# A change to a kernel

A Trainium2 kernel in raw Bass. Each change is traced through the code before it is run; then its result is given, and at the end why.

## The inputs

From the reference program:

~~~python
D_MODEL = 1024
BATCH = 1
SEQ = 256
DEPTH = 2
N_MEM = 256
HEAD_DIM = 64
MIX_WIDTH = D_MODEL
MEM_HEADS = 4
MEM_WIDTH = MEM_HEADS * HEAD_DIM
MAIN_WIDTH = MIX_WIDTH - MEM_WIDTH
SB_HEADS = MAIN_WIDTH // HEAD_DIM
CONV_WIDTH = 3
D_FF = -(-8 * D_MODEL // (3 * 256)) * 256
N_A_LAYERS = DEPTH // 2
N_B_LAYERS = DEPTH - N_A_LAYERS
BLOCK_Q = 128
EPS = 1e-6
DEPTH_2 = 1
GRID_W = 64
CTX_LEN = 256
N_MOD = 6
SGU_WIDTH = 1024
SGU_CHUNK = 128
SGU_GROUPS = 8
SGU_GROUP_DIM = SGU_WIDTH // SGU_GROUPS
GLA_HEADS = 4
GLA_KEY_DIM = D_MODEL // 2
GLA_VAL_DIM = D_MODEL
GLA_HEAD_K = GLA_KEY_DIM // GLA_HEADS
GLA_HEAD_V = GLA_VAL_DIM // GLA_HEADS
GLA_RANK = 16
GLA_GATE_NORMALIZER = 16.0
GLA_CHUNK = 64
D_FF_2 = 2816
CONV_K = 3
IN_SPLITS = (SGU_WIDTH, SGU_WIDTH, GLA_KEY_DIM, GLA_VAL_DIM, D_MODEL, D_MODEL, GLA_KEY_DIM, GLA_VAL_DIM, 2 * GLA_RANK)
D_IN = sum(IN_SPLITS)
OFF_KVG = sum(IN_SPLITS[:6])
_drawn_inputs = setup_inputs
def setup_inputs(seed=0):
    out = dict(first_inputs(seed))
    for name, value in second_inputs(seed + 1).items():
        if name != "x":
            out[name + "_2"] = value
    return out
def setup_inputs(seed=0):
    import zlib
    import numpy as np
    out = dict(_drawn_inputs(seed))
    spreads = {}
    factors = {'kv_norm': 17.176,
     'ffn_norm': 3.302,
     'mem_norm': 8.0,
     'final_norm': 2.761,
     'ctx_2': 3.027,
     'c_ctx_2': 4.365,
     'b_ada_2': 5.273,
     'sgu_ln_g_2': 26.73,
     'sgu_ln_b_2': 200.0,
     'sgu_b_2': 13.506,
     'gla_w2_2': 3.039,
     'gla_b2_2': 8.0,
     'gla_norm_g_2': 15.176,
     'ffn_conv_b_2': 64.0,
     'norm2_g_2': 5.302}
    for name, (base, spread) in spreads.items():
        noise = np.random.default_rng([zlib.crc32(name.encode()), seed]).standard_normal(out[name].shape)
        drawn = base * np.exp(spread * noise) if base else spread * noise
        out[name] = __import__('jax').numpy.asarray(drawn.astype(out[name].dtype))
    for name, factor in factors.items():
        out[name] = (out[name] * factor).astype(out[name].dtype)
    return out
~~~

## The kernel

This version passes the check below. Parts that the changes do not touch are left out, as marked.

~~~python
from contextlib import ExitStack, contextmanager
import numpy as np
import concourse.bass as bass
from concourse import mybir
P = 128
D = 1024
KC = D // P
T = 256
TT = T // P
FF = 2816
FC = FF // P
HD = 64
MAIN = 768
MC = MAIN // P
SBH = MAIN // HD
MEMH = 4
NMOD = 48
GH = 4
GCH = 64
GN = T // GCH
ROWS, COLS = 4, 64
RANK = 16
EPS = 1e-6
RING = 4
# ... lines 25 to 27 left out
ACT = mybir.ActivationFunctionType
ALU = mybir.AluOpType
AX = mybir.AxisListType.X
EN = mybir.EngineType
ENGINES = [EN.PE, EN.Activation, EN.DVE, EN.Pool, EN.SP]
FFN_SLOTS = 3 * FC
N_SLOTS = (2 * (2 + 2) + 20 + KC + FFN_SLOTS + 12 + KC + KC + FFN_SLOTS + NMOD + 13
           + 8 + 8 + 1 + 4 + 4 + 8 + 8 + 8 + 8 + 3 * KC + FFN_SLOTS)
VEC_PARTS = [("mem_norm", 8), ("mix0", 8), ("mix1", 8), ("kv", 8), ("ffn0", 8), ("ffn1", 8), ("final", 8),
             ("norm1", 8), ("norm2", 8), ("final2", 8), ("conv", 3 * MC), ("b_ada", NMOD),
             ("gla_b2", 2 * GH), ("gla_g", 8), ("fconv", 9 * FC), ("fconv_b", FC), ("c", 16)]
VEC_AT, VEC_N = {}, 0
for _name, _n in VEC_PARTS:
    VEC_AT[_name] = VEC_N
    VEC_N += _n
class Mark:
    def __init__(self, counter, n, loop):
        self.counter, self.n, self.loop = counter, n, loop
    def value(self):
        if self.loop is None:
            return self.n
        per = self.loop.per.get(self.counter, 0)
        if self.loop.open:
            return self.n + self.loop.i * per
        return self.n + (self.loop.count - 1) * per
class Counter:
    def __init__(self, sem):
        self.sem, self.n, self.loop = sem, 0, None
    def after(self, instruction):
        instruction.then_inc(self.sem, 1)
        self.n += 1
        return Mark(self, self.n, self.loop)
    def last(self):
        return Mark(self, self.n, self.loop)
class Loop:
    def __init__(self, i, count, per):
        self.i, self.count, self.per, self.open = i, count, per, True
def wait(engine, *marks):
    for m in marks:
        if m is not None:
            engine.wait_ge(m.counter.sem, m.value())
def build(nc, stream, vec, xT, memT, ctxT, sq_consts, masks, scan_mask, sgu_bc, sgu_wT, gla_w2, out):
    pe, act, dve, pool, sp = nc.tensor, nc.scalar, nc.vector, nc.gpsimd, nc.sync
    with ExitStack() as ctx:
        def sb(name, shape, dt=F32):
            return ctx.enter_context(nc.sbuf_tensor(name, shape, dt))
        def sem(name):
            return ctx.enter_context(nc.semaphore(name))
# ... lines 76 to 78 left out
        X = sb("X", [P, KC, T])
        H = (sb("H_hi", [P, KC, T], F32R), sb("H_lo", [P, KC, T], F32R))
        Y = (sb("Y_hi", [P, KC, T], F32R), sb("Y_lo", [P, KC, T], F32R))
        SQ = sb("SQ", [P, KC, T])
        RS = sb("RS", [P, 2, T])
        G = (sb("G_hi", [P, T], F32R), sb("G_lo", [P, T], F32R))
        GF = sb("GF", [P, 2, T])
# ... lines 86 to 88 left out
        V = sb("V", [P, VEC_N])
        MOD = sb("MOD", [P, NMOD, 2])
        GS = sb("GS", [P, 3, KC])
        CW = sb("CW", [P, KC, P], F32R)
        ROWS4 = sb("ROWS4", [4, 512])
        EPS_COL = sb("EPS_COL", [P, 1])[:]
        CSF = sb("CSF", [P, KC, 2])
        small = sb("small", [P, 64])
        W2 = sb("W2", [P, 512])
        LR = sb("LR", [P, T])
        ARENA = sb("ARENA", [P, 24832])
        def area(at, *shape):
            n = int(np.prod(shape))
            assert at + n <= 24832
            v = ARENA[:, at:at + n]
            if len(shape) == 1:
                return v
            names = "abc"[:len(shape)]
            return v.rearrange(f"p ({' '.join(names)}) -> p {' '.join(names)}",
                               **{names[i]: shape[i] for i in range(1, len(shape))})
        PS = ctx.enter_context(nc.psum_tensor("PS", [P, 8, 512], F32))
        loaded = [sem(f"loaded{r}") for r in range(RING)]
        s_mem, s_x, s_first, s_second = sem("mem_load"), sem("x_load"), sem("first_loads"), sem("second_loads")
        s_late = sem("late_loads")
        s_out = sem("stored")
        hi, lo, used = Counter(sem("split_hi")), Counter(sem("split_lo")), Counter(sem("slot_used"))
        cP, cA, cD, cG = (Counter(sem(f"{e}_steps")) for e in ("pe", "act", "dve", "pool"))
        counters = [hi, lo, used, cP, cA, cD, cG]
        @contextmanager
        def loop(count, slots, act_steps, dve_steps, pool_steps=0):
# ... lines 119 to 132 left out
        def refill():
            n = hi.n
            if n >= N_SLOTS:
                return
            r, this = n % RING, hi.loop
            step = 0 if this is None else this.i * this.per[hi]
            if n >= RING:
                sp.wait_ge(lo.sem, step + (n - RING + 1))
            sp.dma_start(raw[r][:], stream[n] if this is None else
                         stream[bass.ds(step + n, 1)].rearrange("a p n -> (a p) n")).then_inc(loaded[r], 16)
            act.wait_ge(loaded[r], (0 if this is None else this.i * (16 * this.per[hi] // RING))
                        + 16 * (n // RING + 1))
            if n >= RING:
                act.wait_ge(used.sem, step + (n - RING + 1))
            m = hi.after(act.activation(w_hi[r][:], raw[r][:], ACT.Copy))
            wait(dve, m)
            lo.after(dve.tensor_tensor(w_lo[r][:], raw[r][:], w_hi[r][:], ALU.subtract))
        def slot():
            n = used.n
            pe.wait_ge(lo.sem, n + 1 + (0 if used.loop is None else used.loop.i * used.loop.per[used]))
            return n % RING
        free = {b: [] for b in range(8)}
        def claim(*banks):
            for b in banks:
                wait(pe, *free[b])
                free[b] = []
        def emptied(banks, *marks):
            for b in banks:
                free[b] = list(marks)
        def mm3(o, wh, wl, xh, xl, start, stop):
            pe.matmul(o, wh, xh, start=start, stop=False, skip_group_check=True)
            pe.matmul(o, wh, xl, start=False, stop=False, skip_group_check=True)
            return pe.matmul(o, wl, xh, start=False, stop=stop, skip_group_check=True)
        def mm(o, w, x, start=True, stop=True):
            return pe.matmul(o, w, x, start=start, stop=stop, skip_group_check=True)
        def tall_slot(o, h, ready=()):
            r = slot()
            for k in range(KC):
                if ready:
                    wait(pe, ready[k])
                w = slice(k * P, (k + 1) * P)
                last = mm3(o, w_hi[r][:, w], w_lo[r][:, w], h[0][:, k], h[1][:, k], k == 0, k == KC - 1)
            return used.after(last)
        def wide_slot(outs, h, width, part):
            r = slot()
            per = D // width
            for kk in range(per):
                k = part * per + kk
                w = slice(kk * width, (kk + 1) * width)
                for t, o in enumerate(outs):
                    tk = slice(t * P, (t + 1) * P)
                    mm(o, h[0][:, k, tk], w_hi[r][:, w], k == 0, False)
                    mm(o, h[1][:, k, tk], w_hi[r][:, w], False, False)
                    last = mm(o, h[0][:, k, tk], w_lo[r][:, w], False, k == KC - 1)
            return used.after(last)
        def gain(name, c):
            at = VEC_AT[name] + c
            return V[:, at:at + 1]
        def fence(*engines):
            for e in engines:
                wait(e, cA.last(), cD.last(), cG.last())
        def run(tasks):
            while tasks:
                try:
                    next(tasks[0])
                    return
                except StopIteration:
                    tasks.pop(0)
        def finish(tasks):
            while tasks:
                run(tasks)
        def project(count, h, evac, bg=None, ready=(), bg_steps=1, then=None):
            def one(i, straight):
                b = used.n % RING
                if straight:
                    claim(b)
                m = tall_slot(PS[:, b, 0:T], h, ready if straight and i == 0 else ())
                marks = evac(i, PS[:, b, 0:T], m)
                if straight:
                    emptied([b], *marks)
                if then and i == count - 1:
                    then(i)
                refill()
                if then and i != count - 1:
                    then(i)
            k0 = 0
            if count >= 2 * RING and bg is None and not ready and then is None:
                claim(0, 1, 2, 3)
                k0 = count // RING * RING
                with loop(count // RING, RING, *[RING * s for s in evac.steps]) as i:
                    for k in range(RING):
                        one(i * RING + k, False)
                emptied(range(4), cA.last(), cD.last())
            for k in range(k0, count):
                one(k, True)
                for _ in range(bg_steps):
                    run(bg)
        def project_tokens(width, h, dst, banks, bg=None, bg_steps=1):
            claim(*banks)
            for part in range(KC * width // D):
                m = wide_slot([PS[:, b, 0:width] for b in banks], h, width, part)
                if part == KC * width // D - 1:
                    wait(act, m)
                    m = cA.after(act.activation(dst, PS[:, banks[0]:banks[1] + 1, 0:width], ACT.Copy))
                    emptied(banks, m)
                refill()
                for _ in range(bg_steps):
                    run(bg)
            return m
        def at_chunk(buf, i):
            if type(i) is int:
                return buf[:, i]
            return buf[:, bass.ds(i, 1)].rearrange("p a t -> p (a t)")
        def copy_out(buf, before=None):
            def evac(i, o, m):
                wait(act, m, before)
                return [cA.after(act.activation(at_chunk(buf, i), o, ACT.Copy))]
            evac.steps = (1, 0)
            return evac
        def split(src, dst, ready, shift=None, low=None):
            wait(act, ready)
            if shift is None:
                a = cA.after(act.activation(dst[0], src, ACT.Copy))
                if low is not None:
                    wait(pool, a, ready)
                    return cG.after(pool.tensor_tensor(dst[1], src, dst[0], ALU.subtract))
                wait(dve, a, ready)
                return cD.after(dve.tensor_tensor(dst[1], src, dst[0], ALU.subtract))
            a = cA.after(act.activation(dst[0], src, ACT.Identity, bias=shift))
            wait(dve, a, ready)
            return cD.after(dve.scalar_tensor_tensor(dst[1], src, shift, dst[0], ALU.add, ALU.subtract))
        def power(dst, src, scale, m):
            wait(act, m)
            m = cA.after(act.activation(dst, src, ACT.Ln, bias=EPS_COL, scale=scale))
            wait(act, m)
            return cA.after(act.activation(dst, dst, ACT.Exp, scale=-0.5))
        def squares(src, ready, at=SQ):
            marks = []
            for c in range(0, KC, 2):
                wait(act, *(ready[c:c + 2] if type(ready) is list else [ready]))
                m = cA.after(act.activation(at[:, c:c + 2], src[:, c:c + 2], ACT.Square))
                marks += [m, m]
            return marks
        def sum_squares(marks, b=4, at=SQ):
            claim(b)
            for k in range(KC):
                wait(pe, marks[k])
                last = mm(PS[:, b, 0:T], ONES, at[:, k], k == 0, k == KC - 1)
            return cP.after(last)
        def inverse_rms(m, dst, b=4):
            m = power(dst, PS[:, b, 0:T], 1.0 / D, m)
            emptied([b], m)
            return m
        def apply_norm(src, g, rs, m_rs, dst, shift=None, via=SQ):
            wait(dve, m_rs)
            marks, outs = [], []
            for c in range(KC + 1):
                if c < KC:
                    marks.append(cD.after(dve.scalar_tensor_tensor(via[:, c], src[:, c], g(c), rs,
                                                                   ALU.mult, ALU.mult)))
                if c:
                    k = c - 1
                    outs.append(split(via[:, k], (dst[0][:, k], dst[1][:, k]), marks[k], shift and shift(k),
                                      low="pool" if shift is None and k % 2 else None))
                yield
            return outs
        def whole(task, refills=0):
            left = KC + 1 - refills
            while True:
                left -= 1
                if refills and -refills <= left < 0:
                    refill()
                try:
                    next(task)
                except StopIteration as e:
                    return e.value
        def silu_set():
            act.preload_act_table(ACT.Silu)
        def exp_set():
            act.preload_act_table_set("natural_log_exp_and_others")
        MEM = area(0, KC, T)
        n_second = 0
        sp.dma_start(V[:], vec).then_inc(s_first, 16)
        sp.dma_start(MEM, memT).then_inc(s_mem, 16)
        sp.dma_start(consts[:], sq_consts).then_inc(s_first, 16)
        for dst, src in ((mask_sb[:], masks), (scan_m[:], scan_mask), (W2[0:RANK, :], gla_w2[0]),
                         (W2[32:32 + RANK, :], gla_w2[1])):
            pool.dma_start(dst, src).then_inc(s_second, 16)
            n_second += 16
        IDENT, ONES, TRI, SEL = consts[:, 0], consts[:, 1], consts[:, 2], consts[0:4, 3, 0:2]
# ... lines 323 to 331 left out
        exp_set()
        act.wait_ge(s_mem, 16)
        sq = squares(MEM, None)
        for _ in range(RING):
            refill()
        sp.dma_start(X[:], xT).then_inc(s_x, 16)
        def modulation(g, rows=2, cols=3, held=False):
            claim(rows)
            wait(pe, m_cw)
            for part in range(4):
                r = slot()
                for kk in range(2):
                    k = part * 2 + kk
                    w = slice(kk * 512, (kk + 1) * 512)
                    mm(PS[:, rows, :], CW[:, k], w_hi[r][:, w], k == 0, False)
                    last = mm(PS[:, rows, :], CW[:, k], w_lo[r][:, w], False, k == KC - 1)
                m = used.after(last)
                if not held:
                    refill()
            wait(act, m)
            if mod_read:
                wait(act, mod_read[-1])
            m = cA.after(act.activation(ROWS4[0:4, :], PS[0:4, rows, :], ACT.Copy))
            emptied([rows], m)
            def turn():
                claim(cols)
                wait(pe, m)
                for i in range(4):
                    last = mm(PS[:, cols, 2 * i:2 * i + 2], ROWS4[0:4, i * P:(i + 1) * P], SEL, i == 0, True)
                t = cP.after(last)
                mod_read.append(t)
                wait(dve, t)
                at = VEC_AT["b_ada"] + 4 * g
                d = cD.after(dve.tensor_tensor(
                    MOD[:, 4 * g:4 * g + 4], PS[:, cols, 0:8].rearrange("p (c b) -> p c b", b=2),
                    V[:, at:at + 4].unsqueeze(2).to_broadcast([P, 4, 2]), ALU.add))
                emptied([cols], d)
            return turn
        mod_read = []
        KM = [area(19712 + 512 * l, 2, T) for l in range(2)]
        VM = [area(20736 + 512 * l, TT, 256) for l in range(2)]
        s = sum_squares(sq)
        m_rs = inverse_rms(s, RS[:, 0])
        turn = modulation(0, rows=0, cols=1)
        turn()
        dve.wait_ge(s_mem, 16)
        pool.wait_ge(s_mem, 16)
        mem_ready = apply_norm(MEM, lambda c: gain("mem_norm", c), RS[:, 0], m_rs, Y)
        mem_ready = whole(mem_ready)
        turn = modulation(1, rows=2, cols=3)
        def first_norm():
            nonlocal h_ready
            wait(act, cD.last(), cG.last())
            act.wait_ge(s_x, 16)
            dve.wait_ge(s_x, 16)
            sq = squares(X, None)
            yield
            s = sum_squares(sq, 5)
            yield
            m_rs = inverse_rms(s, RS[:, 1], 5)
            yield
            h_ready = yield from apply_norm(X, lambda c: gain("mix0", c), RS[:, 1], m_rs, H)
        h_ready = None
        bg = [first_norm()]
        for l in range(2):
            project(2, Y, copy_out(KM[l]), bg, mem_ready if l == 0 else (), bg_steps=2)
            if l == 0:
                turn()
            m_vm = project_tokens(256, Y, VM[l], (6, 7), bg, bg_steps=2)
        finish(bg)
        def memory_attention(q, l, EX, PT, ready, bs, os, dst):
            wait(pe, ready)
            claim(*bs)
            for h in range(MEMH):
                c, o = h // 2, HD * (h % 2)
                for t in range(TT):
                    last = mm(PS[:, bs[h], t * T:(t + 1) * T], q[o:o + HD, c, t * P:(t + 1) * P],
                              KM[l][o:o + HD, c, :])
            m = cP.after(last)
            mx, nmx, sm, rc = (small[:, 8 * i:8 * i + 8] for i in range(4))
            yield
            scores = PS[:, bs[0]:bs[3] + 1, :].rearrange("p h (t m) -> p h t m", t=TT)
            wait(dve, m, cD.last())
            m = cD.after(dve.tensor_reduce(mx.rearrange("p (h t) -> p h t", h=4), scores, AX, ALU.max))
            wait(dve, m)
            m = cD.after(dve.tensor_scalar(nmx, mx, -HD ** -0.5, None, ALU.mult))
            yield
            wait(act, m)
            for h in range(MEMH):
                for t in range(TT):
                    i = 2 * h + t
                    m = cA.after(act.activation(EX[:, i], PS[:, bs[h], t * T:(t + 1) * T], ACT.Exp,
                                                bias=nmx[:, i:i + 1], scale=HD ** -0.5,
                                                accum_out=sm[:, i:i + 1]))
                yield
            emptied(bs, m)
            wait(dve, m)
            m = cD.after(dve.reciprocal(rc, sm))
            wait(dve, m)
            for i in range(8):
                m = cD.after(dve.tensor_scalar(EX[:, i], EX[:, i], rc[:, i:i + 1], None, ALU.mult))
                if i % 4 == 3:
                    yield
            wait(pe, m)
            claim(*bs)
            pts = []
            for h in range(MEMH):
                for mt in range(TT):
                    for t in range(TT):
                        last = pe.transpose(PS[:, bs[h], mt * T + t * P:mt * T + (t + 1) * P],
                                            EX[:, 2 * h + t, mt * P:(mt + 1) * P], IDENT)
                m = cP.after(last)
                wait(act, m)
                pts.append(cA.after(act.activation(PT[:, h], PS[:, bs[h]], ACT.Copy)))
                yield
            emptied(bs, pts[-1])
            claim(*os)
            for h in range(MEMH):
                wait(pe, pts[h])
                c, o = h // 2, HD * (h % 2)
                for mt in range(TT):
                    last = mm(PS[o:o + HD, os[c], 0:T], VM[l][:, mt, h * HD:(h + 1) * HD],
                              PT[:, h, mt * T:(mt + 1) * T], mt == 0, mt == 1)
                if h % 2:
                    m = cP.after(last)
                    yield
                    m = split(PS[:, os[c], 0:T], (dst[0][:, MC + c], dst[1][:, MC + c]), m)
                    emptied([os[c]], m)
                    y_ready[MC + c] = m
            yield
        y_ready = [None] * KC
        def down(ready, first=False, final=False):
            r = slot()
            wait(pe, ready)
            for c in range(KC):
                w = slice(c * P, (c + 1) * P)
                last = mm3(PS[:, 4 + c // 2, (c % 2) * T:(c % 2 + 1) * T], w_hi[r][:, w], w_lo[r][:, w],
                           G[0][:], G[1][:], first and c % 2 == 0, final)
            return used.after(last)
        def hidden(d, after_down=None):
            wait(act, after_down)
            split(GF[:, 1], (G[0][:], G[1][:]), d)
        JB = 4
        def ffn(pair, ready, steps, last_loops=0, bg=None):
            claim(0, 1, 2, 3)
            before = cD.last()
            hidden(pair(0, 0, before, ready))
            run(bg)
            claim(4, 5, 6, 7)
            before = cD.last()
            hidden(pair(1, 1, before, ()), down(before, first=True))
            refill()
            run(bg)
            loops = (FC - 2) // JB - last_loops
            with loop(loops, 3 * JB, JB * steps[0], JB * steps[1], JB * steps[2]) as i:
                for k in range(JB):
                    before = cD.last()
                    hidden(pair(i * JB + (2 + k), k % 2, before, ()), down(before))
                    refill()
            for j in range(2 + JB * loops, FC):
                before = cD.last()
                hidden(pair(j, j % 2, before, ()), down(before))
                refill()
            m = down(cD.last(), final=True)
            emptied(range(4), cA.last(), cD.last())
            refill()
            return m
        def swiglu_pair(j, parity, before, ready):
            gb, ub = 2 * parity, 2 * parity + 1
            m = tall_slot(PS[:, gb, 0:T], H, ready)
            wait(act, m, before)
            a = cA.after(act.activation(GF[:, 0], PS[:, gb, 0:T], ACT.Silu))
            refill()
            m = tall_slot(PS[:, ub, 0:T], H)
            wait(dve, m, a, before)
            d = cD.after(dve.tensor_tensor(GF[:, 1], PS[:, ub, 0:T], GF[:, 0], ALU.mult))
            refill()
            return d
        def add_down(m, scale=None):
            marks = []
            wait(dve, m)
# ... lines 513 to 525 left out
        class Residual:
            def __init__(self, scale=None):
                self.scale = scale
            def __call__(self, i, o, m):
                wait(dve, m)
                if self.scale is None:
                    d = cD.after(dve.tensor_tensor(X[:, i], o, X[:, i], ALU.add))
                else:
                    d = cD.after(dve.scalar_tensor_tensor(X[:, i], o, self.scale(i), X[:, i],
                                                          ALU.mult, ALU.add))
                self.added = d
                return [d]
            def square(self, i):
                wait(act, self.added)
                a = cA.after(act.activation(SQ[:, i], X[:, i], ACT.Square))
                wait(pool, a)
                if i:
                    wait(pool, self.sum)
                    a = cG.after(pool.tensor_tensor(SQ[:, 0], SQ[:, 0], SQ[:, i], ALU.add))
                self.sum = a
        def output_projection(y, ready, scale=None):
            fence(act)
            res = Residual(scale)
            project(KC, y, res, [], ready, then=res.square)
            claim(4)
            wait(pe, res.sum)
            return cP.after(mm(PS[:, 4, 0:T], ONES, SQ[:, 0]))
        QP = area(0, 2, T)
        CG = area(1024, MC, T)
        CU = area(5120, MC, T + 2)
        CV = area(6784, MC, T)
        m_pad = cD.after(dve.memset(CU[:, :, 0:2], 0.0))
        conv_ready = [None] * MC
        def tap3(t, c):
            at = VEC_AT["conv"] + t * MC + c
            return V[:, at:at + 1]
        def conv_input(i, o, m):
            wait(dve, m, c_ready[i])
            d = cD.after(dve.tensor_tensor(CU[:, i, 2:T + 2], o, CG[:, i], ALU.mult))
            cu_ready.append(d)
            return [d]
        def conv_taps(i):
            d = cu_ready[i]
            wait(act, d, m_pad)
            a = cA.after(act.activation(CV[:, i], CU[:, i, 0:T], ACT.Copy, scale=tap3(0, i)))
            wait(dve, a, d)
            for t in (1, 2):
                d = cD.after(dve.scalar_tensor_tensor(CV[:, i], CU[:, i, t:t + T], tap3(t, i), CV[:, i],
                                                      ALU.mult, ALU.add))
                if t == 1:
                    wait(dve, d)
            conv_ready[i] = d
        c_ready, cu_ready, gated = [], [], []
        def keep_c(i, o, m):
            wait(act, m)
            c_ready.append(cA.after(act.activation(CG[:, i], o, ACT.Copy)))
            return [c_ready[-1]]
        def gate_b(i, o, m):
            wait(dve, m, conv_ready[i])
            gated.append(cD.after(dve.tensor_tensor(CV[:, i], o, CV[:, i], ALU.mult)))
            return [gated[i]]
        def gated_split(i):
            y_ready[i] = split(CV[:, i], (Y[0][:, i], Y[1][:, i]), gated[i])
        fence(act)
        project(2, H, copy_out(QP), None, h_ready)
        bg = [memory_attention(QP, 0, area(8448, 8, T), area(10496, 4, 512), cA.last(),
                               (4, 5, 6, 7), (4, 5), Y)]
        project(MC, H, keep_c, bg)
        project(MC, H, conv_input, bg, then=conv_taps)
        project(MC, H, gate_b, bg, then=gated_split)
        finish(bg)
        s = output_projection(Y, y_ready)
        m_rs = inverse_rms(s, RS[:, 0])
        turn = modulation(2)
        ready = whole(apply_norm(X, lambda c: gain("ffn0", c), RS[:, 0], m_rs, H))
        silu_set()
        m = ffn(swiglu_pair, ready, (2, 2, 0))
        exp_set()
        KS = area(21760, MC, T)
        VS = area(23296, TT, MAIN)
        QB1 = area(0, KC, T)
        NB = 3 * P
        HG = 2
        NG = SBH // HG
        IN_FLIGHT = 3
        ZS = area(2048, IN_FLIGHT * HG, NB)
        LN = area(4352, IN_FLIGHT * HG, NB)
        AM = area(6656, SBH, NB)
        FMASK = area(11264, P)
        causal = mask_sb[:, 0]
        turn()
        fence(pool)
        pool.wait_ge(s_second, n_second)
        m_am = cG.after(pool.memset(AM.bitcast(U32), 0))
        m_fm = cG.after(pool.tensor_copy(FMASK, causal))
        x_ready = add_down(m)
        sq = squares(X, x_ready)
        turn = modulation(3)
        s = sum_squares(sq)
        m_rs = inverse_rms(s, RS[:, 0])
        turn()
        turn = modulation(4)
        h_ready = whole(apply_norm(X, lambda c: gain("mix1", c), RS[:, 0], m_rs, H))
        def kv_norm():
            nonlocal kv_ready
            fence(dve)
            kv_ready = yield from apply_norm(X, lambda c: gain("kv", c), RS[:, 0], m_rs, Y)
        turn()
        fence(act)
        kv_ready = None
        bg = [kv_norm()]
        project(2, H, copy_out(QB1[:, MC:KC]), bg, h_ready, bg_steps=2)
        bg.append(memory_attention(QB1[:, MC:KC], 1, area(11392, 8, T), area(13440, 4, 512), cA.last(),
                                   (4, 5, 6, 7), (4, 5), H))
        project(MC, H, copy_out(QB1), bg, bg_steps=2)
        m_q = cA.last()
        def in_flight(g):
            g = g % IN_FLIGHT
            return slice(g * HG, (g + 1) * HG)
# ... lines 645 to 722 left out
        def stick_output():
            for c in range(MC):
                b = 4 + c // 2
                if c % 2 == 0:
                    claim(b)
                wait(pe, am[c * 2 // HG])
                for i in range(2):
                    h, o = 2 * c + i, HD * i
                    ot = PS[o:o + HD, b, (c % 2) * T:(c % 2 + 1) * T]
                    mm(ot, VS[:, 0, h * HD:(h + 1) * HD], AM[:, h, 0:T], c % 2 == 0, False)
                    last = mm(ot[:, P:T], VS[:, 1, h * HD:(h + 1) * HD], AM[:, h, T:NB], False, True)
                m = cP.after(last)
                if c % 2:
                    y = (H[0][:, c - 1:c + 1], H[1][:, c - 1:c + 1])
                    m = split(PS[:, b].rearrange("p (c t) -> p c t", c=2), y, m)
                    emptied([b], m)
                    y_ready[c - 1] = y_ready[c] = m
                yield
        k_marks = []
        def keep_k(i, o, m):
            wait(act, m)
            k_marks.append(cA.after(act.activation(KS[:, i], o, ACT.Copy)))
            return [k_marks[-1]]
# ... lines 746 to 748 left out
        project(MC, Y, keep_k, bg, kv_ready, bg_steps=2)
        project_tokens(512, Y, VS[:, :, 0:512], (0, 1), bg, 2)
        m_v = project_tokens(256, Y, VS[:, :, 512:768], (2, 3), bg, 2)
        finish(bg)
        wait(pe, m_v)
        bg = [stick_output()]
        finish(bg)
        CTX = area(4096, KC, T)
        n_late = 0
        fence(act)
        BC = area(20736, 3, D)
        WS = area(23808, KC, P)
        for dst, src in ((CTX, ctxT), (BC, sgu_bc), (WS, sgu_wT)):
            act.dma_start(dst, src).then_inc(s_late, 16)
            n_late += 16
        s = output_projection(H, y_ready)
        m_rs = inverse_rms(s, RS[:, 0])
        turn = modulation(5)
        ready = whole(apply_norm(X, lambda c: gain("ffn1", c), RS[:, 0], m_rs, H))
        turn()
        SH1, SC1, G1, SH2, SC2, G2 = (lambda c, b=0, k=k: MOD[:, 8 * k + c, b:b + 1] for k in range(6))
        def scaled_gain(i, k, b, name):
            at = VEC_AT[name]
            wait(dve, cD.last())
            return cD.after(dve.scalar_tensor_tensor(GS[:, i], MOD[:, 8 * k:8 * k + 8, b], 1.0,
                                                     V[:, at:at + 8], ALU.add, ALU.mult))
        scaled_gain(0, 1, 1, "norm1")
        m_gs = scaled_gain(1, 1, 0, "norm1")
        CSQ = area(6144, KC, T)
        for e in (act, dve):
            e.wait_ge(s_late, n_late)
        wait(act, m_gs)
        sq = squares(CTX, None, CSQ)
        s = sum_squares(sq, 5, CSQ)
        m_rs = inverse_rms(s, RS[:, 1], 5)
        wait(dve, m_gs)
        ctx_ready = whole(apply_norm(CTX, lambda c: GS[:, 0, c:c + 1], RS[:, 1], m_rs, Y,
                                     lambda c: SH1(c, 1), CSQ))
        silu_set()
        m_down = ffn(swiglu_pair, ready, (2, 2, 0))
        exp_set()
        UB, VSB = area(0, KC, T), area(2048, TT, D)
        RB, GA = area(4096, KC, T), area(6144, KC, T)
        GB = area(8192, KC, T)
        KB, QB, VB = area(10240, GH, T), area(11264, GH, T), area(12288, TT, D)
        QD = area(14336, 2, GH, T)
        KI, KD = area(0, 2, GH, T), area(2048, 2, GH, T)
        CKI, CKD = area(6144, 2, GH, T), area(8192, 2, GH, T)
        ST = [area(at, 2 * GH, 256) for at in (16384, 18432, 0, 10240)]
        SC = KD
        LA = SQ[:].rearrange("p (d h) t -> p d h t", d=2)
        KDT = SQ[:].rearrange("p c (a t) -> p (c a) t", a=2)
        def flat(ap):
            return ap.rearrange("p h t -> p (h t)")
        def lr_out(i, o, m):
            wait(act, m)
            return [cA.after(act.activation(LR[:], o, ACT.Copy))]
        def values(h, bg, steps=1):
            project_tokens(512, h, VB[:, :, 0:512], (0, 1), bg, steps)
            return project_tokens(512, h, VB[:, :, 512:1024], (2, 3), bg, steps)
        def block1_end():
# ... lines 810 to 816 left out
            m_rs = inverse_rms(s, RS[:, 0])
            wait(dve, m_rs)
            marks = []
            for c in range(KC):
# ... lines 821 to 831 left out
        bg = [block1_end()]
        run(bg)
        project(1, Y, lr_out, bg, bg_steps=2)
        m_lr = cA.last()
        project(GH, Y, copy_out(KB), bg, bg_steps=2)
# ... lines 837 to 927 left out
        bg = [context_states()]
# ... lines 929 to 932 left out
        finish(bg)
        def spatial_gating():
            fence(act)
            fence(dve)
            m = cA.after(act.activation(VSB[:, 0], VSB[:, 0], ACT.Gelu))
            m = cA.after(act.activation(VSB[:, 1], VSB[:, 1], ACT.Gelu))
            yield
            mu = cA.after(act.activation(UB[:, 0:4], UB[:, 0:4], ACT.Gelu))
            mu = cA.after(act.activation(UB[:, 4:8], UB[:, 4:8], ACT.Gelu))
            exp_set()
            wait(dve, m)
            st = small[:, 0:24].rearrange("p (t a s) -> p t a s", t=2, a=2)
            mv = small[:, 24:28].rearrange("p (t a) -> p t a", t=2)
# ... lines 946 to 956 left out
            for t in range(TT):
# ... lines 958 to 960 left out
                m = cD.after(dve.tensor_tensor(VSB[:, t], VSB[:, t], BC[:, 0], ALU.mult))
                yield
                wait(dve, m)
                m = cD.after(dve.tensor_tensor(VSB[:, t], VSB[:, t], BC[:, 1], ALU.add))
                yield
            wait(pe, m)
            pe.wait_ge(s_late, n_late)
            for c in range(KC):
                b = 4 + c // 2
                if c % 2 == 0:
                    claim(b)
                for t in range(TT):
                    last = mm(PS[:, b, (c % 2) * T + t * P:(c % 2) * T + (t + 1) * P],
# ... lines 974 to 992 left out
        bg = [spatial_gating()]
# ... lines 994 to 1001 left out
        DEC = small[:, 32:64].rearrange("p (d h n) -> p d h n", d=2, h=GH)
        def linear_attention():
# ... lines 1004 to 1044 left out
            SCF = SC.rearrange("p d h (t c) -> p d (h t) c", t=TT)
# ... lines 1046 to 1141 left out
        def ob_split(hh):
            two = slice(2 * hh, 2 * hh + 2)
            m = split(SQ[:, two], (H[0][:, two], H[1][:, two]), obs[hh])
            ob_ready.extend([m, m])
        states, obs, ob_ready, silu_r, head_bank = [None], [], [], [], 3
        def branch_a(i, o, m):
            wait(dve, m, sg)
            return [cD.after(dve.tensor_tensor(GA[:, i], o, GA[:, i], ALU.mult))]
        bg = [linear_attention()]
# ... lines 1151 to 1158 left out
            m = cD.after(dve.scalar_tensor_tensor(RB[:, c], RB[:, c], gain("gla_g", c), GB[:, c],
                                                  ALU.mult, ALU.mult))
        silu_r.append(m)
        wait(act, m)
        project(KC, H, copy_out(GB), bg)
        m_gb = cA.last()
        project(KC, Y, branch_a, bg, y_ready)
        m_a = cD.last()
        finish(bg)
        turn = modulation(6)
        wait(act, m_gb)
        sgb = cA.after(act.activation(GB, GB, ACT.Sigmoid))
        exp_set()
        turn()
        def branch_b(i, o, m):
            wait(dve, m, sgb)
            d = cD.after(dve.tensor_tensor(GB[:, i], o, GB[:, i], ALU.mult))
            wait(dve, d, m_a)
            e = cD.after(dve.tensor_tensor(GB[:, i], GA[:, i], GB[:, i], ALU.add))
            merged.append(e)
            return [d]
        def merged_split(i):
            y_ready[i] = split(GB[:, i], (Y[0][:, i], Y[1][:, i]), merged[i])
        merged = []
        project(KC, H, branch_b, [], ob_ready, then=merged_split)
        s = output_projection(Y, y_ready, scale=lambda c: G1(c))
        m_rs = inverse_rms(s, RS[:, 0])
        for g in (7, 8, 9):
            turn = modulation(g)
            turn()
        scaled_gain(2, 4, 0, "norm2")
        wait(dve, cD.last())
        wait(act, cD.last())
        ready = whole(apply_norm(X, lambda c: GS[:, 2, c:c + 1], RS[:, 0], m_rs, H, lambda c: SH2(c)))
        for g in (10, 11):
            turn = modulation(g)
            turn()
        IMG = area(0, ROWS + 2, COLS + 2)
        ACC = area(512, 2, ROWS, COLS)
        fence(dve)
        cD.after(dve.memset(IMG, 0.0))
        act.preload_act_table(ACT.Gelu)
        def column(name, j):
            at = VEC_AT[name]
            return V[:, at + j:at + j + 1] if type(j) is int else V[:, bass.ds(j + at, 1)]
        def tap(t, j):
            return column("fconv", j + t * FC)
# ... lines 1206 to 1237 left out
        m_rs = inverse_rms(s, RS[:, 0])
        wait(dve, m_rs)
        OUT = area(0, KC, T)
        for c in range(KC):
            m = cD.after(dve.scalar_tensor_tensor(OUT[:, c], X[:, c], gain("final2", c), RS[:, 0],
                                                  ALU.mult, ALU.mult))
            if c % 4 == 3:
                wait(sp, m)
                sp.dma_start(out[:, c - 3:c + 1], OUT[:, c - 3:c + 1]).then_inc(s_out, 16)
        sp.wait_ge(s_out, 2 * 16)
def _tall(w, first, count):
    return w[:, first * P:(first + count) * P].reshape(KC, P, count, P).transpose(2, 1, 0, 3).reshape(count, P, D)
def _wide(w, first, width):
    per = D // width
    return w[:, first:first + width].reshape(KC // per, per, P, width).transpose(0, 2, 1, 3) \
        .reshape(KC // per, P, D)
def _ffn(gate, up, down):
    g, u, d = _tall(gate, 0, FC), _tall(up, 0, FC), down.reshape(FC, P, D)
    parts = [g[0:1], u[0:1]]
    for j in range(1, FC):
        parts += [g[j:j + 1], u[j:j + 1], d[j - 1:j]]
    return parts + [d[FC - 1:]]
def _fm(a):
    return np.ascontiguousarray(a.T.reshape(-1, P, a.shape[0]).transpose(1, 0, 2))
def _cols(v):
    v = v.reshape(-1, v.shape[-1])
    return v.reshape(v.shape[0], -1, P).transpose(2, 0, 1).reshape(P, -1)
def layout(i):
    w_ada = i["w_ada_2"][0]
    ada = [_wide(w_ada, g * 512, 512) for g in range(NMOD // 4)]
    a_in, w_in, kv, b_in = i["a_in"][0], i["w_in_2"][0], i["w_kv_shared"], i["b_in"][0]
    at = np.cumsum([0, 8, 8, 4, 8, 8, 8, 4, 8])
# ... lines 1270 to 1277 left out
    parts = [ada[0], ada[1]]
# ... lines 1279 to 1282 left out
    parts += [ada[3], ada[4], _tall(b_in, MC, 2), _tall(b_in, 0, MC), _tall(kv, 0, MC), _wide(kv, MAIN, 512),
              _wide(kv, MAIN + 512, 256), _tall(i["w_o"][1], 0, KC), ada[5]]
    parts += _ffn(i["w_gate"][1], i["w_up"][1], i["w_down"][1])
    parts += [lr, _tall(w_in, k, 4)] + values
    parts += [_tall(w_in, u, 8), _wide(w_in, vs * P, 512), _wide(w_in, vs * P + 512, 512)]
    parts += [lr, _tall(w_in, k, 4), _tall(w_in, q, 4)] + values
    parts += [_tall(w_in, r, 24), _tall(i["w_br_a_2"][0], 0, KC), ada[6]]
    parts += [_tall(i[n][0], 0, KC) for n in ("w_br_b_2", "w_o_2")]
    parts += ada[7:]
    parts += _ffn(up[:, :FF], up[:, FF:], i["ffn_w_down_2"][0])
    stream = np.concatenate(parts)
    assert stream.shape == (N_SLOTS, P, D), stream.shape
    c2 = np.stack([i["c_2"][0], i["c_ctx_2"]])
    vec = {
        "mem_norm": _cols(i["mem_norm"]), "mix0": _cols(i["mix_norm"][0]), "mix1": _cols(i["mix_norm"][1]),
# ... lines 1298 to 1319 left out
def kernel(**inputs):
    import concourse.bacc as bacc
    from concourse.bass_utils import run_bass_kernel_spmd
    arrays = layout({k: np.asarray(v) for k, v in inputs.items()})
    nc = bacc.Bacc("TRN2", target_bir_lowering=False, num_devices=1, dynamic_dma_scratch_size=1024)
    args = [nc.dram_tensor(k, a.shape, mybir.dt.from_np(a.dtype), kind="ExternalInput").ap()
            for k, a in arrays.items()]
    out = nc.dram_tensor("outT", (P, KC, T), F32, kind="ExternalOutput").ap()
    build(nc, *args, out)
    r = run_bass_kernel_spmd(nc, [arrays], core_ids=[0])
    got = r.results[0]["outT"]
    return np.ascontiguousarray(got.transpose(2, 1, 0).reshape(1, T, D))
~~~

## The check

Each version is built for the chip and then run in the instruction-level simulator with its race detector on. The run must end, and the outputs must be finite and agree with the reference within bounds. A version can fail by a data race, a semaphore race, a deadlock, NaN or inf, wrong values, a read of memory that it has not written, or a refusal by the build. The simulator fills memory that was never written with NaN and refuses most reads of bytes that still belong to an earlier tile.

## Change 1, to the kernel above

~~~diff
--- before.py
+++ after.py
@@ -109,7 +109,7 @@
         PS = ctx.enter_context(nc.psum_tensor("PS", [P, 8, 512], F32))
         loaded = [sem(f"loaded{r}") for r in range(RING)]
         s_mem, s_x, s_first, s_second = sem("mem_load"), sem("x_load"), sem("first_loads"), sem("second_loads")
-        s_late = sem("late_loads")
+        s_ctx, s_late = sem("ctx_load"), sem("sgu_loads")
         s_out = sem("stored")
         hi, lo, used = Counter(sem("split_hi")), Counter(sem("split_lo")), Counter(sem("slot_used"))
         cP, cA, cD, cG = (Counter(sem(f"{e}_steps")) for e in ("pe", "act", "dve", "pool"))
@@ -335,7 +335,7 @@
         for _ in range(RING):
             refill()
         sp.dma_start(X[:], xT).then_inc(s_x, 16)
-        def modulation(g, rows=2, cols=3, held=False):
+        def modulation(g, rows=2, cols=3, held=False, bg=None):
             claim(rows)
             wait(pe, m_cw)
             for part in range(4):
@@ -348,14 +348,14 @@
                 m = used.after(last)
                 if not held:
                     refill()
-            wait(act, m)
-            if mod_read:
-                wait(act, mod_read[-1])
-            m = cA.after(act.activation(ROWS4[0:4, :], PS[0:4, rows, :], ACT.Copy))
-            emptied([rows], m)
+                if part < 3:
+                    run(bg)
             def turn():
+                wait(act, m, *mod_read[-1:])
+                a = cA.after(act.activation(ROWS4[0:4, :], PS[0:4, rows, :], ACT.Copy))
+                emptied([rows], a)
                 claim(cols)
-                wait(pe, m)
+                wait(pe, a)
                 for i in range(4):
                     last = mm(PS[:, cols, 2 * i:2 * i + 2], ROWS4[0:4, i * P:(i + 1) * P], SEL, i == 0, True)
                 t = cP.after(last)
@@ -366,14 +366,14 @@
                     MOD[:, 4 * g:4 * g + 4], PS[:, cols, 0:8].rearrange("p (c b) -> p c b", b=2),
                     V[:, at:at + 4].unsqueeze(2).to_broadcast([P, 4, 2]), ALU.add))
                 emptied([cols], d)
-            return turn
+                yield
+            return turn()
         mod_read = []
         KM = [area(19712 + 512 * l, 2, T) for l in range(2)]
         VM = [area(20736 + 512 * l, TT, 256) for l in range(2)]
         s = sum_squares(sq)
         m_rs = inverse_rms(s, RS[:, 0])
-        turn = modulation(0, rows=0, cols=1)
-        turn()
+        whole(modulation(0, rows=0, cols=1))
         dve.wait_ge(s_mem, 16)
         pool.wait_ge(s_mem, 16)
         mem_ready = apply_norm(MEM, lambda c: gain("mem_norm", c), RS[:, 0], m_rs, Y)
@@ -396,7 +396,7 @@
         for l in range(2):
             project(2, Y, copy_out(KM[l]), bg, mem_ready if l == 0 else (), bg_steps=2)
             if l == 0:
-                turn()
+                whole(turn)
             m_vm = project_tokens(256, Y, VM[l], (6, 7), bg, bg_steps=2)
         finish(bg)
         def memory_attention(q, l, EX, PT, ready, bs, os, dst):
@@ -543,10 +543,12 @@
                     wait(pool, self.sum)
                     a = cG.after(pool.tensor_tensor(SQ[:, 0], SQ[:, 0], SQ[:, i], ALU.add))
                 self.sum = a
-        def output_projection(y, ready, scale=None):
+        def output_projection(y, ready, scale=None, bg=()):
             fence(act)
             res = Residual(scale)
-            project(KC, y, res, [], ready, then=res.square)
+            bg = list(bg)
+            project(KC, y, res, bg, ready, then=res.square, bg_steps=2)
+            finish(bg)
             claim(4)
             wait(pe, res.sum)
             return cP.after(mm(PS[:, 4, 0:T], ONES, SQ[:, 0]))
@@ -596,10 +598,10 @@
         finish(bg)
         s = output_projection(Y, y_ready)
         m_rs = inverse_rms(s, RS[:, 0])
-        turn = modulation(2)
-        ready = whole(apply_norm(X, lambda c: gain("ffn0", c), RS[:, 0], m_rs, H))
+        turn = modulation(2, rows=6, cols=7, held=True)
+        ready = whole(apply_norm(X, lambda c: gain("ffn0", c), RS[:, 0], m_rs, H), 4)
         silu_set()
-        m = ffn(swiglu_pair, ready, (2, 2, 0))
+        m = ffn(swiglu_pair, ready, (2, 2, 0), bg=[turn])
         exp_set()
         KS = area(21760, MC, T)
         VS = area(23296, TT, MAIN)
@@ -613,7 +615,6 @@
         AM = area(6656, SBH, NB)
         FMASK = area(11264, P)
         causal = mask_sb[:, 0]
-        turn()
         fence(pool)
         pool.wait_ge(s_second, n_second)
         m_am = cG.after(pool.memset(AM.bitcast(U32), 0))
@@ -623,18 +624,21 @@
         turn = modulation(3)
         s = sum_squares(sq)
         m_rs = inverse_rms(s, RS[:, 0])
-        turn()
-        turn = modulation(4)
-        h_ready = whole(apply_norm(X, lambda c: gain("mix1", c), RS[:, 0], m_rs, H))
+        whole(turn)
+        turn = modulation(4, rows=6, cols=7, held=True)
+        h_ready = whole(apply_norm(X, lambda c: gain("mix1", c), RS[:, 0], m_rs, H), 4)
         def kv_norm():
             nonlocal kv_ready
             fence(dve)
             kv_ready = yield from apply_norm(X, lambda c: gain("kv", c), RS[:, 0], m_rs, Y)
-        turn()
         fence(act)
+        CTX, CSQ = area(15488, KC, T), area(17536, KC, T)
+        fence(sp)
+        sp.dma_start(CTX, ctxT).then_inc(s_ctx, 16)
         kv_ready = None
         bg = [kv_norm()]
         project(2, H, copy_out(QB1[:, MC:KC]), bg, h_ready, bg_steps=2)
+        bg[:] = [turn] + bg
         bg.append(memory_attention(QB1[:, MC:KC], 1, area(11392, 8, T), area(13440, 4, 512), cA.last(),
                                    (4, 5, 6, 7), (4, 5), H))
         project(MC, H, copy_out(QB1), bg, bg_steps=2)
@@ -753,39 +757,44 @@
         wait(pe, m_v)
         bg = [stick_output()]
         finish(bg)
-        CTX = area(4096, KC, T)
-        n_late = 0
+        SH1, SC1, G1, SH2, SC2, G2 = (lambda c, b=0, k=k: MOD[:, 8 * k + c, b:b + 1] for k in range(6))
+        def scaled_gain(i, k, b, name):
+            at = VEC_AT[name]
+            return cD.after(dve.scalar_tensor_tensor(GS[:, i], MOD[:, 8 * k:8 * k + 8, b], 1.0,
+                                                     V[:, at:at + 8], ALU.add, ALU.mult))
+        def context_norm():
+            nonlocal ctx_ready
+            wait(dve, cD.last())
+            scaled_gain(0, 1, 1, "norm1")
+            m_gs = scaled_gain(1, 1, 0, "norm1")
+            for e in (act, dve):
+                e.wait_ge(s_ctx, 16)
+            wait(act, m_gs)
+            sq = squares(CTX, None, CSQ)
+            yield
+            claim(5)
+            for k in range(KC):
+                wait(pe, sq[k])
+                last = mm(PS[:, 5, 0:T], ONES, CSQ[:, k], k == 0, k == KC - 1)
+                if k % 4 == 3:
+                    s = cP.after(last)
+                    yield
+            m_rs = inverse_rms(s, RS[:, 1], 5)
+            wait(dve, m_gs)
+            ctx_ready = yield from apply_norm(CTX, lambda c: GS[:, 0, c:c + 1], RS[:, 1], m_rs, Y,
+                                              lambda c: SH1(c, 1), CSQ)
+        ctx_ready = None
         fence(act)
         BC = area(20736, 3, D)
         WS = area(23808, KC, P)
-        for dst, src in ((CTX, ctxT), (BC, sgu_bc), (WS, sgu_wT)):
+        for dst, src in ((BC, sgu_bc), (WS, sgu_wT)):
             act.dma_start(dst, src).then_inc(s_late, 16)
-            n_late += 16
-        s = output_projection(H, y_ready)
+        s = output_projection(H, y_ready, bg=[context_norm()])
         m_rs = inverse_rms(s, RS[:, 0])
-        turn = modulation(5)
-        ready = whole(apply_norm(X, lambda c: gain("ffn1", c), RS[:, 0], m_rs, H))
-        turn()
-        SH1, SC1, G1, SH2, SC2, G2 = (lambda c, b=0, k=k: MOD[:, 8 * k + c, b:b + 1] for k in range(6))
-        def scaled_gain(i, k, b, name):
-            at = VEC_AT[name]
-            wait(dve, cD.last())
-            return cD.after(dve.scalar_tensor_tensor(GS[:, i], MOD[:, 8 * k:8 * k + 8, b], 1.0,
-                                                     V[:, at:at + 8], ALU.add, ALU.mult))
-        scaled_gain(0, 1, 1, "norm1")
-        m_gs = scaled_gain(1, 1, 0, "norm1")
-        CSQ = area(6144, KC, T)
-        for e in (act, dve):
-            e.wait_ge(s_late, n_late)
-        wait(act, m_gs)
-        sq = squares(CTX, None, CSQ)
-        s = sum_squares(sq, 5, CSQ)
-        m_rs = inverse_rms(s, RS[:, 1], 5)
-        wait(dve, m_gs)
-        ctx_ready = whole(apply_norm(CTX, lambda c: GS[:, 0, c:c + 1], RS[:, 1], m_rs, Y,
-                                     lambda c: SH1(c, 1), CSQ))
+        turn = modulation(5, rows=6, cols=7, held=True)
+        ready = whole(apply_norm(X, lambda c: gain("ffn1", c), RS[:, 0], m_rs, H), 4)
         silu_set()
-        m_down = ffn(swiglu_pair, ready, (2, 2, 0))
+        m_down = ffn(swiglu_pair, ready, (2, 2, 0), bg=[turn])
         exp_set()
         UB, VSB = area(0, KC, T), area(2048, TT, D)
         RB, GA = area(4096, KC, T), area(6144, KC, T)
@@ -936,6 +945,7 @@
             fence(dve)
             m = cA.after(act.activation(VSB[:, 0], VSB[:, 0], ACT.Gelu))
             m = cA.after(act.activation(VSB[:, 1], VSB[:, 1], ACT.Gelu))
+            dve.wait_ge(s_late, 2 * 16)
             yield
             mu = cA.after(act.activation(UB[:, 0:4], UB[:, 0:4], ACT.Gelu))
             mu = cA.after(act.activation(UB[:, 4:8], UB[:, 4:8], ACT.Gelu))
@@ -964,7 +974,7 @@
                 m = cD.after(dve.tensor_tensor(VSB[:, t], VSB[:, t], BC[:, 1], ALU.add))
                 yield
             wait(pe, m)
-            pe.wait_ge(s_late, n_late)
+            pe.wait_ge(s_late, 2 * 16)
             for c in range(KC):
                 b = 4 + c // 2
                 if c % 2 == 0:
@@ -1162,14 +1172,21 @@
         wait(act, m)
         project(KC, H, copy_out(GB), bg)
         m_gb = cA.last()
+        for g in (6, 7, 8):
+            turn = modulation(g, bg=bg)
+            run(bg)
+            whole(turn)
         project(KC, Y, branch_a, bg, y_ready)
         m_a = cD.last()
         finish(bg)
-        turn = modulation(6)
+        turn = modulation(9)
+        whole(turn)
         wait(act, m_gb)
         sgb = cA.after(act.activation(GB, GB, ACT.Sigmoid))
         exp_set()
-        turn()
+        wait(dve, cD.last())
+        scaled_gain(2, 4, 0, "norm2")
+        m_gs = cD.last()
         def branch_b(i, o, m):
             wait(dve, m, sgb)
             d = cD.after(dve.tensor_tensor(GB[:, i], o, GB[:, i], ALU.mult))
@@ -1182,17 +1199,13 @@
         merged = []
         project(KC, H, branch_b, [], ob_ready, then=merged_split)
         s = output_projection(Y, y_ready, scale=lambda c: G1(c))
+        wait(dve, m_gs)
+        wait(act, m_gs)
         m_rs = inverse_rms(s, RS[:, 0])
-        for g in (7, 8, 9):
-            turn = modulation(g)
-            turn()
-        scaled_gain(2, 4, 0, "norm2")
-        wait(dve, cD.last())
-        wait(act, cD.last())
-        ready = whole(apply_norm(X, lambda c: GS[:, 2, c:c + 1], RS[:, 0], m_rs, H, lambda c: SH2(c)))
-        for g in (10, 11):
-            turn = modulation(g)
-            turn()
+        turn = modulation(10, held=True)
+        ready = whole(apply_norm(X, lambda c: GS[:, 2, c:c + 1], RS[:, 0], m_rs, H, lambda c: SH2(c)), 4)
+        whole(turn)
+        whole(modulation(11))
         IMG = area(0, ROWS + 2, COLS + 2)
         ACC = area(512, 2, ROWS, COLS)
         fence(dve)
@@ -1286,9 +1299,9 @@
     parts += [lr, _tall(w_in, k, 4)] + values
     parts += [_tall(w_in, u, 8), _wide(w_in, vs * P, 512), _wide(w_in, vs * P + 512, 512)]
     parts += [lr, _tall(w_in, k, 4), _tall(w_in, q, 4)] + values
-    parts += [_tall(w_in, r, 24), _tall(i["w_br_a_2"][0], 0, KC), ada[6]]
+    parts += [_tall(w_in, r, 24), *ada[6:9], _tall(i["w_br_a_2"][0], 0, KC), ada[9]]
     parts += [_tall(i[n][0], 0, KC) for n in ("w_br_b_2", "w_o_2")]
-    parts += ada[7:]
+    parts += ada[10:]
     parts += _ffn(up[:, :FF], up[:, FF:], i["ffn_w_down_2"][0])
     stream = np.concatenate(parts)
     assert stream.shape == (N_SLOTS, P, D), stream.shape
~~~

### Trace

1. Hunks in order.
 - `s_ctx` is split off `s_late`.
 - `modulation` gains `bg`. `turn` becomes a generator that also holds the copy from `PS[0:4, rows]` to `ROWS4`.
 - Calls of g=0 and g=1 go through `whole`.
 - `output_projection` takes `bg` with two steps per slot.
 - g=2, 4, 5 move to banks 6 and 7, held. g=2 and g=5 turn inside `ffn`, and g=4 inside a projection.
 - `CTX` moves to 15488 and `CSQ` to 17536, loaded on `sp`.
 - `context_norm` becomes a background task on bank 5.
 - The `s_late` waits become 32 on `dve` and `pe`.
 - g=6, 7, 8 run before branch a, g=9 after it, g=10 held, and g=11 last. The stream order in `layout` follows.

2. Generator semantics. `return turn()` executes nothing until the first `next`. Inside, the name `m` is only read, so it is the closure's last `used` mark. `wait(act, m, *mod_read[-1:])` reads `mod_read` when the turn runs, so the wait names the latest PE read of `ROWS4`. PE then waits `a`, DVE waits `t`, and one yield follows. `whole` takes that yield and then StopIteration. The ROWS4 write-after-read and read-after-write pairs are both covered.

3. Does bank 2 stay safe for g=1 until its later evacuation? g=0 and g=1 use 8 slots, so `used.n` = 8. `project(2, Y, ...)` takes banks 8%4=0 and 1. `first_norm` uses bank 5. `whole(turn)` then frees 2 and claims 3, before tokens on 6 and 7. Nothing claims 2 in between.

4. Held refills. `whole(task, 4)` starts `left` at 5. `apply_norm` yields nine times, so `left` runs 4, 3, 2, 1, 0, -1, -2, -3, -4, and refill runs at the last four; the tenth `next` gives -5, without refill. Four held slots get four refills, and `hi.n` is back at `used.n`+4 before `ffn`. PE can consume all four because they were loaded already, and ACT's wait on `used` names matmuls emitted earlier. No cycle.

5. g=2 and g=5 in `ffn`. After `hidden(pair(0...))`, `run(bg)` empties 6, claims 7, and empties 7. `claim(4, 5, 6, 7)` comes next and waits those marks. The second `run` pops the generator before the dynamic loop opens, so no mark is made in the loop. The down group starts afterwards with `first and c % 2 == 0`. Could bank 6 be overwritten before the turn? The norm uses no PSUM, and pair 0 uses banks 0 and 1. It stays intact.

6. g=4. Its matmuls claim bank 6, and the two H projections use one of banks 0-3 each. `kv_norm` uses no PSUM. `bg[:] = [turn] + bg` puts the turn ahead of `memory_attention`, which claims 4-7. `kv_norm` ran 4 steps earlier; the turn takes one step and the remaining 5 follow, within the 12 steps of the next projection. So `kv_ready` is set before `project(MC, Y, keep_k, ...)`. Attention's writes to H come one step later than before, further behind the H readers.

7. CTX placement. CTX is 15488..17536 and CSQ 17536..19584. PT of memory attention is 13440..15488, and KM starts at 19712. ZS, LN, AM and FMASK end at 11392. These areas do not overlap; lines 645 to 722 of the stick part are left out and are not guessed at. `fence(sp)` waits only marks emitted earlier, and the refills those depend on precede it on SP, so it cannot lock. Readers: ACT and DVE wait `s_ctx` at 16, the full increment of one DMA. PE reads only CSQ, after `sq[k]`. The Trainium skill's DMA page says the full 16 means the data has landed.

8. `context_norm` beside the projection. It claims bank 5, emptied by `stick_output`; projection uses 0-3, and bank 4 is claimed only at the end. Its accumulation spans a yield, but the other matmuls clear other banks, and the skill's PSUM page limits the clearing to the output's bank. `s` of k=7 reaches `inverse_rms`. Local `s` and `m_rs` do not replace the outer ones.

9. Is Y still read by PE when the context split writes it? ACT waited on the last value-projection mark in `project_tokens` (2, 3), and is in order; DVE's low half waits on ACT's `a`. All kv reads of Y precede that mark. The first reader of the new Y is `lr_out`; before it `ffn`'s `down` makes PE wait `cD.last()`, beyond the splits. The order holds.

10. `scaled_gain` lost its own wait. The first two calls write GS[:,0] and GS[:,1] and only read MOD and V; one `wait(dve, cD.last())` precedes them and covers g=2 and g=3. ACT and DVE both wait `m_gs` before using gains or `SH1`. For GS[:,2], MOD 32..39 comes from g=8 and g=9, both turned before the call, and DVE waits first. SH2 is g=6 and g=7, also covered by `m_gs`, which both engines wait.

11. BC and WS. `s_late` now gets two DMAs, so 32 is both complete. DVE waits before the printed BC reads and PE before WS. The destinations overlap VM, KS and VS; `fence(act)` follows the last stick split, whose mark depends on PE's VS reads. Some reads at 946 to 992 are left out, but they sit after the DVE wait in that generator.

12. g=6, 7, 8 with `bg`. Bank 2 holds an accumulation across three `run(bg)` plus one more. Does `linear_attention` claim bank 2? Its lines are left out, and `head_bank` starts at 3. The surrounding projections rotate through banks 0-3, so a lasting hold there would already meet their claims; a short use inside a step cannot be excluded from print. Its writes to H through `ob_split` come after the GB projection's reads and before branch b, either way.

13. Stream. Consumption is GB, ada 6, 7, 8, br_a, ada 9, br_b, w_o, ada 10, 11, ffn. `layout` gives `*ada[6:9]`, br_a, `ada[9]`, br_b and w_o_2, `ada[10:]`. Each ada block is 4 slots, so `used.n % 4` at every projection and loop is unchanged, and the total stays N_SLOTS.

14. End. g=10 is held on bank 2, with no claim of 2 until its turn; g=11 follows. MOD 40..47 is complete before `fence(dve)`.

15. Weighing: no printed line gives a fault. The riskiest new access is bank 2 held while `linear_attention` runs, resting partly on left-out lines; the riskiest printed one is the context split into Y, closed by ACT's wait in `project_tokens` and DVE's `wait(dve, a, ready)`. The forecast is a pass.

Verdict before the run: it passes the check (chance of passing: 82 in 100).

### Result

The version passed the check.

## Why change 1 passed

A near version failed with a data race:

~~~text
RaceCondition: Single-core race (core 0)
READ(ARENA) without proper synchronization with prior op WRITE(ARENA) that updates sgu_loads to 16, but this READ only waited on sgu_loads >= 0. The prior op is SDMA packets on HWDGE queue of Activation (qActDynamicHW) engines 0,1,2,3,4,5,6,7,8,9,10,11,12,13,14,15 (#0 on engine 0).
Prior Instruction I-4224 : ACT DMACopy wait:S[pool_steps]>=29 out=[dt.float32@ARENA_set+20736:[[24832, 128], [1, 3072]]] in=[dt.float32@sgu_bc_set:[[3072, 128], [1, 3072]]] queue=qActDynamicHW mode=Copy oob_is_err=True cce_op=AluOpType.bypass single_packet=False ant_dge_precooked=True  update:S[sgu_loads]+=16
[cut]
~~~

From that version to this one:

~~~diff
--- before.py
+++ after.py
@@ -946,4 +946,5 @@
             m = cA.after(act.activation(VSB[:, 0], VSB[:, 0], ACT.Gelu))
             m = cA.after(act.activation(VSB[:, 1], VSB[:, 1], ACT.Gelu))
+            dve.wait_ge(s_late, 2 * 16)
             yield
             mu = cA.after(act.activation(UB[:, 0:4], UB[:, 0:4], ACT.Gelu))
~~~

The change removes the loop `for e in (act, dve): e.wait_ge(s_late, n_late)`. In the earlier kernel this made DVE wait for all three late loads (48) before the context norm, hence long before spatial gating. CTX now has `s_ctx`. BC and WS stay on `s_late`, and of the load semaphores `context_norm` waits only `s_ctx`.

The break could come where DVE multiplies and adds `BC[:, 0]` and `BC[:, 1]` in `spatial_gating`. The waits there are on engine marks, and a DMA completion advances none of them. The new `dve.wait_ge(s_late, 2 * 16)` stands before the first printed BC read. Two DMAs add 16 each, so 32 means both have landed. PE has its own wait before its gating matmuls.

The near version lacks only that line. Its message names the Activation-queue write at `ARENA_set+20736`, 3072 floats per partition, which is exactly `BC = area(20736, 3, D)`, and a READ that "only waited on sgu_loads >= 0". The reading instruction is cut from the message; DVE's BC operand is likely, since adding a DVE wait cured it.

The deciding rule is the checker's, shown in the message: a read needs proper synchronization with the DMA's write, here a wait on the writing DMA's semaphore. The Trainium skill's DMA page agrees that only the full increment shows landed data. Neither version has a chip run (not run).

The trace in hindsight. Step 11 decided it: two DMAs, value 32, DVE waiting before the BC reads and PE before WS. Recounted, `BC` spans 20736 to 23808 and `WS` 23808 to 24832, over VM, KS and VS as stated. Step 15 ranked the bank 2 hold and the split into Y as riskiest, while the near run failed on BC. Step 12 rested on left-out `linear_attention` lines, both for bank 2 and for its "come after the GB projection's reads". Steps 7 and 11 also left omitted lines open. The pass settles those doubts for the simulator only.

To carry over. When a DMA is moved to its own semaphore and a shared early wait is removed, list every engine that reads each remaining destination and find the full-count wait before the first read, its own or that of an engine whose later mark it has waited for (as DVE reads `raw` behind ACT's mark in `refill`); engine-step marks alone do not cover a DMA.
